# A change to a kernel

A Trainium2 kernel in raw Bass. Each change is traced through the code before it is run; then its result is given, and at the end why.

## The inputs

From the reference program:

~~~python
D_MODEL = 1024
BATCH = 1
SEQ = 512
DEPTH = 2
N_A = max(1, DEPTH // 2)
N_B = DEPTH - N_A
HGRN_HEADS = 8
HGRN_DK = D_MODEL // HGRN_HEADS
HGRN_DV = D_MODEL // HGRN_HEADS
HGRN_FDIM = HGRN_HEADS * HGRN_DK
HGRN_CHUNK = 16
SB_HEADS = 8
SB_HEAD_DIM = 128
SB_DIM = SB_HEADS * SB_HEAD_DIM
SB_QBLOCK = 128
PEER_HEADS = 4
PEER_NKEYS = 128
PEER_N = PEER_NKEYS * PEER_NKEYS
PEER_DK = 256
PEER_TOPK = 16
PEER_TOKEN_BLOCK = 128
NORM_EPS = 1e-6
DEPTH_2 = 1
H_A = 4
DK_A = 128
DV_A = 128
W_A = H_A * DV_A
CONV_W = 4
CHUNK = 64
H_B = 4
R_KV = 128
DV_B = 128
W_B = H_B * DV_B
H_IDX = 8
D_IDX = 64
TOPK_MAX = 256
Q_BLOCK = 128
N_BUCKETS = 32
MAX_EXACT = 16
MAX_DIST = 128
EPS = 1e-6
SPLITS = (3 * W_A, W_A, H_A, H_A, H_B * R_KV, R_KV, W_B, H_IDX * D_IDX, D_IDX, H_IDX)
SPLIT_OFFSETS = (3072 // 2, 2048, 2052, 2056, 2568, 2696, 3208, 3720, 3784)
D_IN = 3792
_drawn_inputs = setup_inputs
def setup_inputs(seed=0):
    out = dict(first_inputs(seed))
    for name, value in second_inputs(seed + 1).items():
        if name != "x":
            out[name + "_2"] = value
    return out
def setup_inputs(seed=0):
    import zlib
    import numpy as np
    out = dict(_drawn_inputs(seed))
    spreads = {}
    factors = {'norm_mix_g': 5.547,
     'norm_ffn_g': 11.333,
     'hgrn_lb_logits': 3.596,
     'hgrn_onorm_g': 7.281,
     'kv_ada_b': 5.399,
     'kv_norm_g': 7.911,
     'final_norm_g': 2.695,
     'b_ada_2': 4.402,
     'g_gdn_2': 27.914,
     'g_kv_2': 8.0,
     'rel_bias_2': 2.828,
     'g_post_2': 10.834}
    for name, (base, spread) in spreads.items():
        noise = np.random.default_rng([zlib.crc32(name.encode()), seed]).standard_normal(out[name].shape)
        drawn = base * np.exp(spread * noise) if base else spread * noise
        out[name] = __import__('jax').numpy.asarray(drawn.astype(out[name].dtype))
    for name, factor in factors.items():
        out[name] = (out[name] * factor).astype(out[name].dtype)
    return out
~~~

## The kernel

This version passes the check below. Parts that the changes do not touch are left out, as marked.

~~~python
import math
from contextlib import ExitStack
import numpy as np
import concourse.bass as bass
from concourse import mybir
P = 128
D = 1024
S = 512
NB = S // P
KT = D // P
NK = 128
NSLOT = 64
HD = 128
EPS = 1e-6
BIG = 1e30
NW = 4
NDIAG = 8
GELU_AT, GATE_AT, DIAG_AT, ADD_AT = 18, 20, 21, 27
# ... lines 19 to 25 stand in the diff
F32 = mybir.dt.float32
I32 = mybir.dt.int32
U32 = mybir.dt.uint32
ADD, SUB, MUL, MAX = ALU.add, ALU.subtract, ALU.mult, ALU.max
SH1, SC1, G1, SH2, SC2, G2 = range(6)
LAYER1, MKV, MA2, NVEC = 6, 12, 14, 17
def constants():
    i = np.arange(P)
    r, c = i[:, None], i[None, :]
    blocks = {}
    def add(name, a):
        blocks[name] = np.ascontiguousarray(np.broadcast_to(a, (P, a.shape[1])), dtype=np.float32)
    def same(n):
        return r // n == c // n
    add("iota16", np.arange(16.0)[None, :])
    add("eps", np.full((P, 1), EPS))
    add("one", np.ones((P, 1)))
    add("lnq", np.full((P, 1), -0.5 * math.log(HD)))
# ... lines 44 to 51 left out
    add("sums", np.concatenate([(r >= 16 * lo) & (r < 16 * hi) for lo, hi in spans], axis=1) * 1.0)
# ... lines 53 to 75 left out
ALWAYS = ("iota16", "eps", "one", "lnq", "ident", "ones")
FOR_HGRN = ("tri16", "after16", "after", "sums", "m16")
FOR_SB = ("ntri", "nones", "keepd", "negd")
FOR_SECOND = ("tri64", "after64", "neg64", "lev0", "lev1", "lev2", "lev3", "lev4", "lev5", "negc")
FOR_BIAS = ("bucket",)
# ... lines 81 to 91 left out
class Engine:
    def __init__(self):
        self.queue, self.work = [], 0
    def wait(self, sem, n=None):
        n = sem.n if n is None else n
        assert n <= sem.n, "a wait for what is not queued yet"
        if n > 0:
            self.queue.append(lambda e: e.wait_ge(sem.handle, n))
    def do(self, fn, inc=None, by=1):
        if inc is None:
# ... lines 102 to 111 left out
class Loader(Engine):
    def dma(self, out, in_, inc):
        return self.do(lambda e: e.dma_start(out, in_), inc, 16)
# ... lines 115 to 149 left out
class Scalar(Engine):
# ... lines 151 to 153 left out
    def act(self, out, a, func, scale=1.0, bias=0.0, accum=None, inc=None):
# ... lines 155 to 161 left out
        if accum is None:
# ... lines 163 to 166 left out
class Tensor(Engine):
# ... lines 168 to 170 left out
    def turn(self, out, a, ident, inc=None):
# ... lines 172 to 179 left out
    def c(self, o, n):
        assert o + n <= self.n
        return self.mem[:, self.off + o:self.off + o + n]
    def r(self, a, b):
        return self.c(0, a * b).rearrange("p (a b) -> p a b", a=a)
    def r4(self, a, b, c):
        return self.c(0, a * b * c).rearrange("p (a b c) -> p a b c", a=a, b=b)
    def part(self, o, n):
        assert o + n <= self.n
        return Tile(self.mem, self.off + o, n)
class Lane:
    def __init__(self, banks, full):
        self.banks, self.full, self.end = banks, full, []
class Kernel:
    def __init__(self, nc, ctx, io):
        self.io = io
        def sem(name):
            return Sem(ctx.enter_context(nc.semaphore(name)))
        self.V, self.A, self.T = Vector(), Scalar(nc), Tensor()
        self.G, self.L = Loader(), Loader()
# ... lines 200 to 207 stand in the diff
        self.s_u = [sem(f"u{k}") for k in range(4)]
        self.s_v = [sem(f"v{k}") for k in range(4)]
        self.s_out = [sem(f"out{k}") for k in range(NB)]
        self.s_wdone = sem("wdone")
        self.nw = 0
        self.s_cact, self.s_gacc, self.s_gsum, self.s_mod = (sem(n) for n in ("cact", "gacc", "gsum", "mod"))
        self.s_bias, self.s_lb = sem("bias"), sem("lb")
        self.s_proj, self.s_gate = sem("proj"), sem("fgate")
        self.s_cols1, self.s_row = sem("cols1"), sem("row")
        self.s_k1, self.s_lf, self.s_ex, self.s_kd, self.s_qd, self.s_kt, self.s_lev, self.s_sc, self.s_state, \
            self.s_og = (sem(n) for n in ("k1", "lf", "ex", "kd", "qd", "kt", "lev", "sc", "state", "og"))
        self.s_res, self.s_hmix, self.s_hend, self.s_fin = (sem(n) for n in ("res", "hmix", "hend", "fin"))
        self.s_rsM, self.s_rsK = sem("rsM"), sem("rsK")
        self.s_hn2, self.s_hT, self.s_qr, self.s_score, self.s_tk, self.s_gexp, self.s_gates, self.s_expert = (
            sem(n) for n in ("hn2", "hT", "qr", "score", "tk", "gexp", "gates", "expert"))
        self.s_dot, self.s_gelu, self.s_wt, self.s_diag, self.s_acc, self.s_vadd, self.s_tail = (
            sem(n) for n in ("dot", "gelu", "wt", "diag", "acc", "vadd", "tail"))
        self.s_dg, self.s_nTa, self.s_nTv, self.s_am, self.s_head, self.s_sp, self.s_spv, self.s_a, self.s_run, \
# ... lines 226 to 234 left out
        self.skew = nc.dram_tensor("skew_rows", (P, 4 * 384), F32, kind="Internal").ap()
    def place(self, ctx, nc):
# ... lines 237 to 247 left out
        self.c_always = tile(19 + 256)
# ... lines 249 to 257 left out
        self.subk = tile(D)
        self.sK = tile(2692)
        self.sM = tile(6688)
        self.c_era, self.scr = self.sM.part(0, 608), self.sM.part(608, 6080)
# ... lines 262 to 264 left out
        self.wuv, self.carry = tile(512), tile(36)
# ... lines 266 to 275 left out
        self.KC, self.VC = big.part(4 * D, NB * D), big.part(8 * D, NB * D)
        self.xa, self.xb = big.part(12 * D, 2 * D), big.part(14 * D, 2 * D)
        o = 4 * D
        self.x2T, o = big.part(o, D), o + D
        self.IQ, self.QB, self.ZA, self.ZB = (big.part(o + k * 512, 512) for k in range(4))
        o += 2048
        self.XC, o = big.part(o, 12 * 131), o + 12 * 131
        self.tm, o = big.part(o, 144), o + 144
        self.CKN, self.CKT, self.IK = (big.part(o + k * S, S) for k in range(3))
        o += 3 * S
        self.toep, o = big.part(o, D), o + D
        self.sD = big.part(o, 16 * D - o)
        assert top <= 53208, top
        self.c_second = self.pair
        self.OA, self.OB = self.subk.part(0, 512), self.subk.part(512, 512)
        self.FG, self.GP = self.G1, self.A2
        self.GS = [self.B2.part(0, 512), self.B2.part(512, 512)]
    def small(self, n):
# ... lines 294 to 307 stand in the diff
    def m(self, vec):
        return self.colv.c(8 * vec, 8)
    def begin(self, lane, *engines):
        for e in engines or (self.V, self.A, self.T):
            for sem, n in lane.end:
                e.wait(sem, n)
    def end(self, lane, *sems):
        lane.end = [(sem, sem.n) for sem in sems]
    def weight(self, src, width=P):
        i = self.nw
        self.nw += 1
        self.L.wait(self.s_wdone, i + 1 - NW)
        tile = self.wtiles[i % NW]
        self.L.dma(tile.c(0, KT * width), src, self.s_w[i % NW])
        self.T.wait(self.s_w[i % NW], 16 * (i // NW + 1))
        return tile.r(KT, width)
# ... lines 324 to 334 stand in the diff
        A.act(self.cact.ap, self.col("c", 0, 16), ACT.Silu, inc=self.s_cact)
        V.wait(self.s_cact)
        T.wait(self.s_cact)
    def bias_rows(self):
        A, T, L = self.A, self.T, self.L
        rb, onehot = self.col("rel_bias")[0:32], self.const["bucket"][0:32]
        rows = self.scr.part(1920, 4 * 384)
        for h in range(4):
            T.mm(self.bank[2 + h][:, 0:384], rb[:, h:h + 1].broadcast_to([32, P]), onehot, True, True,
                 inc=self.K.full)
# ... lines 345 to 352 stand in the diff
            src = bass.AP(tensor=self.skew.tensor, offset=127 + P * (1 - near),
                          ap=[[4 * 384 - 1, P], [384, 4], [1, P]])
# ... lines 355 to 361 stand in the diff
        return len(same), same[-1] if same else -1
    def gemv_load(self):
        i = self.nload
        self.nload += 1
        vec, q, k = self.gemv_chunk(i)
        n, last = self.gemv_before(i)
        self.G.wait(self.s_gacc, 2 * (last + 1))
        self.gloads.append(16 * (n + 1))
        self.G.dma(self.atiles[k].ap, self.io["ada"][4 * vec + q, :, :], self.s_r[k])
    def gemv_add(self, i):
        V = self.V
        vec, q, k = self.gemv_chunk(i)
        c0 = 8 if vec >= MA2 else 0
        acc = self.gacc[vec % 2].ap
        V.wait(self.s_r[k], self.gloads[i])
        for kk in range(2):
            w = self.atiles[k].r(2, D)[:, kk, :]
            c = self.cact.c(c0 + 2 * q + kk, 1)
            if q == 0 and kk == 0:
                V.ts(acc, w, c, MUL, inc=self.s_gacc)
            else:
                V.wait(self.s_gacc)
# ... lines 384 to 390 stand in the diff
                 inc=self.s_gsum if o == 7 else None)
    def gemv_end(self, vec):
# ... lines 393 to 419 stand in the diff
        T, A = self.T, self.A
        for half in range(2):
            bank = self.bank[banks[half]]
            for j in range(4):
                c = 4 * half + j
                n = T.mm(bank[:, j * P:(j + 1) * P], cols[:, c:c + 1].broadcast_to([P, P]), self.const["ident"],
                         j == 0, True, inc=full if j == 3 else None)
            A.wait(full, n)
            A.copy(tile.c(half * 512, 512), bank[:, :], inc=self.s_row)
    def rstd(self, src, junk, r, sem, scale=1.0 / D):
        A = self.A
        A.act(junk, src, ACT.Square, accum=r, inc=sem)
        A.wait(sem)
        A.act(r, r, ACT.Ln, scale=scale, bias=self.const["eps"], inc=sem)
        A.wait(sem)
        A.act(r, r, ACT.Exp, scale=-0.5, inc=sem)
    def lower_bounds(self):
        V, A, T = self.V, self.A, self.T
# ... lines 438 to 458 left out
    def hgrn_gain(self):
        V = self.V
        self.a1 = self.small(8)
        V.wait(self.s_mod, SC1 + 1)
        V.stt(self.a1, self.m(SC1), 1.0, self.col("mix_g", 0, 8), ADD, MUL, inc=self.s_am)
        V.wait(self.s_am)
        self.A.wait(self.s_am)
    def hgrn_rows(self, c0, blocks, x, banks, dst, func):
        T, A = self.T, self.A
        n = len(blocks) * P
        xv = x.r(KT, n)
        for c in range(KT):
            w = self.weight(self.io["hgrn_w_in"][c0 + c, :, :])
# ... lines 472 to 477 left out
            done = self.s_wdone.n
            yield
            A.wait(self.s_wdone, done)
            A.act(self.of_blocks(dst, blocks, c * P), bank[:, 0:n].rearrange("p (a b) -> p a b", b=P), func,
                  inc=self.s_proj)
    def hgrn_heads(self, c0, blocks, x, banks, dst, gain):
        T, A, V = self.T, self.A, self.V
        n = len(blocks) * P
        xv = x.r(KT, n)
        for c in range(KT):
            w = self.weight(self.io["hgrn_w_in"][c0 + c, :, :])
# ... lines 489 to 493 left out
            done = self.s_wdone.n
            yield
            out = self.of_blocks(dst, blocks, c * P)
            A.wait(self.s_wdone, done)
            A.act(out, bank[:, 0:n].rearrange("p (a b) -> p a b", b=P), ACT.Silu, inc=self.s_proj)
            if gain is not None and c % 2:
# ... lines 500 to 514 left out
    def hgrn_project(self, blocks):
        V, A, T, M = self.V, self.A, self.T, self.M
        self.begin(M)
        X = self.scr
        x, lb, om = X.part(0, 2 * D), X.part(2 * D, D), X.part(3 * D, D)
        for e in (A, T):
            e.wait(self.s_x23)
        yield from self.normed_T(blocks, X.part(4 * D, 2 * P), X.part(4 * D + 2 * P, D), [(self.a1, self.m(SH1), x)])
# ... lines 523 to 526 left out
        A.wait(self.s_gacc, 2 * EARLY)
# ... lines 528 to 535 left out
        self.end(M, self.s_proj, self.s_gate)
    def hgrn(self, b):
        V, A, T, M = self.V, self.A, self.T, self.M
        self.begin(M)
        X = self.scr
# ... lines 541 to 583 left out
        for i, k in enumerate((7, 4)):
            T.wait(self.s_ex, ex0 + 6 + i)
            for j in range(4):
                n = T.turn(bank[k][:, j * P:(j + 1) * P], k1.c((4 * i + j) * P, P), self.const["ident"],
# ... lines 588 to 652 left out
        for pr in range(2):
            rows, at = slice(64 * pr, 64 * pr + 32), 64 * pr + 32
            A.copy(scv[rows, :, at:at + 32], bank[4][rows, 0:256].rearrange("p (a b) -> p a b", a=KT), inc=self.s_ex)
# ... lines 656 to 706 left out
        self.end(M, self.s_og)
        yield
    def out_proj(self, blocks, weight, lhs, ready):
        V, T, M = self.V, self.T, self.M
# ... lines 711 to 716 left out
        for c in range(KT):
            w = self.weight(self.io[weight][c, :, :])
# ... lines 719 to 724 left out
            done = self.s_wdone.n
# ... lines 726 to 730 left out
            tmp = self.scr.part((c % 2) * 256, n).r(nb, P)
            g1 = self.G1.c(c * P, P).unsqueeze(1).broadcast_to([P, nb, P])
            V.wait(self.s_wdone, done)
# ... lines 734 to 736 left out
        self.end(M, self.s_hmix)
        yield
    def peer_rows(self, layer, lane, banks):
        V, A, T, L = self.V, self.A, self.T, self.L
        o = LAYER1 * layer
        for sem, n in self.K.end:
            L.wait(sem, n)
        L.dma(self.subk.ap, self.io["subk"][layer, :, :], self.s_subk)
# ... lines 745 to 754 left out
        self.end(lane, self.s_row)
        yield
    def peer_gain(self, layer):
        A, T, K = self.A, self.T, self.K
# ... lines 759 to 762 left out
        self.end(K, self.s_row)
        yield
    def peer_query(self, blocks, layer, hT, qr):
        V, A, T, K = self.V, self.A, self.T, self.K
# ... lines 767 to 770 left out
        for i, b in enumerate(blocks):
# ... lines 772 to 776 left out
            A.wait(self.s_dot, NSLOT * (g - 2))
# ... lines 778 to 788 left out
            for half in range(2):
                T.wait(self.s_hT, self.s_hT.n - 1 + half)
                for j in range(4):
                    f = T.turn(self.bank[2 + half][:, j * P:(j + 1) * P], x.c((4 * half + j) * P, P),
# ... lines 793 to 801 left out
        for c in range(KT):
            w = self.weight(self.io["peer_w_q"][KT * layer + c, :, :])
# ... lines 804 to 808 left out
            done = self.s_wdone.n
            yield
            A.wait(self.s_wdone, done)
            A.copy(qv[:, c, :], bank[:, 0:n], inc=self.s_qr)
        self.end(K, self.s_qr)
    def peer_topk(self, blocks, i, layer, qr):
        V, A, T, K, tk = self.V, self.A, self.T, self.K, self.s_tk
# ... lines 816 to 827 left out
        T.wait(self.s_subk)
        T.wait(self.s_qr)
        for half in range(2):
            for j in range(4):
                hp = 4 * half + j
                n = T.mm(self.bank[2 + half][:, j * P:(j + 1) * P], qv[:, hp, i * P:(i + 1) * P],
                         self.subk.c(hp * P, P), j == 0, True, inc=K.full if j == 3 else None)
# ... lines 835 to 925 left out
        self.end(K, self.s_expert)
# ... lines 927 to 931 left out
    def stream_u(self, ev):
        V, G = self.V, self.G
        g, j = divmod(ev, NSLOT)
# ... lines 935 to 941 left out
        G.gather(buf, self.io["peer_u"], self.ex3[g % 3].i32[:, j:j + 1], self.s_u[s])
        V.wait(self.s_u[s], 16 * (ev // 4 + 1))
        V.dot(buf, buf, self.hn3[g % 3].ap, hid.c(j, 1), inc=self.s_dot)
    def stream_gelu(self, ev):
        A = self.A
        g, j = divmod(ev, NSLOT)
# ... lines 948 to 951 left out
    def stream_weight(self, ev):
        V = self.V
        g, j = divmod(ev, NSLOT)
# ... lines 955 to 959 left out
    def stream_diag(self, ev, on_pe):
        A = self.A
        g, j = divmod(ev, NSLOT)
# ... lines 963 to 972 left out
    def stream_add(self, ev):
        V, G, T = self.V, self.G, self.T
        g, j = divmod(ev, NSLOT)
# ... lines 976 to 982 left out
        G.gather(buf.ap, self.io["peer_v"], self.ex3[g % 3].i32[:, j:j + 1], self.s_v[s])
        engine, n = self.adds[ev]
        if engine == "T":
# ... lines 986 to 989 left out
            for half in range(2):
                T.mm(self.bank[half][:, :], self.diag[n % NDIAG].ap, buf.c(half * 512, 512), j == 0, j == NSLOT - 1,
# ... lines 992 to 1015 left out
        V, A, T, M = self.V, self.A, self.T, self.M
# ... lines 1017 to 1040 left out
    def affine(self, blocks, full, affines):
        V, A, T, M = self.V, self.A, self.T, self.M
        n = len(blocks) * P
        per = 512 // n
        for u, f in enumerate(full):
            (V, A)[u % 2].wait(M.full, f)
            for q in range(per):
                j = u * per + q
                for scale, shift, tile in affines:
                    src, dst = self.bank[4 + u][:, q * n:(q + 1) * n], tile.r(KT, n)[:, j, :]
                    if u % 2 == 0:
                        V.ts2(dst, src, scale[:, j:j + 1], MUL, shift[:, j:j + 1], ADD, inc=self.s_nTv)
                    else:
                        A.act(dst, src, ACT.Identity, scale=scale[:, j:j + 1], bias=shift[:, j:j + 1], inc=self.s_nTa)
            if u % 2:
                yield
        T.wait(self.s_nTv)
        T.wait(self.s_nTa)
# ... lines 1059 to 1061 left out
    def proj_heads(self, x, n, weight, chunks, put):
        T = self.T
        xv = x.r(KT, n)
        for c in chunks:
            w = self.weight(self.io[weight][c, :, :])
            bank = self.bank[4 + self.fills % 4]
            T.wait(self.s_head, self.s_head.n - 3)
            self.fills += 1
            for kt in range(KT):
                T.mm(bank[:, 0:n], w[:, kt, :], xv[:, kt, :], kt == 0, kt == KT - 1,
                     inc=self.s_wdone if kt == KT - 1 else None)
            done = self.s_wdone.n
            yield
            self.A.wait(self.s_wdone, done)
            put(c, bank)
    def mix_gain(self, layer):
        A, T, M = self.A, self.T, self.M
        self.begin(M)
        T.wait(self.s_mod, LAYER1 * layer + G1 + 1)
        A.wait(self.s_hmix)
        self.spread(self.G1, self.m(LAYER1 * layer + G1), [4, 5], M.full)
        self.end(M, self.s_row)
        yield
# ... lines 1085 to 1095 stand in the diff
        for e in (V, self.A):
            e.wait(self.s_am)
    def sb_project(self, blocks):
        V, A, T, M = self.V, self.A, self.T, self.M
        self.begin(M, A, T)
        nb = len(blocks)
        n = nb * P
        for e in (A, T):
            e.wait(self.s_hend, blocks[-1] + 1)
        full = yield from self.turned(blocks, self.scr.part(0, n), self.scr.part(512, D))
        for e in (A, V):
            self.begin(self.K, e)
            self.begin(M, e)
        yield from self.affine(blocks, full, [(self.akv, self.m(MKV), self.xa), (self.aq, self.m(LAYER1 + SH1), self.xb)])
        self.fills = 0
        kc = self.KC.r4(NB, KT, P)
        def put_k(c, bank):
            A.copy(kc[:, blocks[0]:blocks[0] + nb, c, :], bank[:, 0:n].rearrange("p (a b) -> p a b", b=P),
# ... lines 1114 to 1116 left out
        for c in range(KT):
            w = self.weight(self.io["kv_w"][KT + c, :, :])
# ... lines 1119 to 1125 left out
            done = self.s_wdone.n
            yield
            A.wait(self.s_wdone, done)
# ... lines 1129 to 1135 left out
        self.end(M, self.s_head)
    def sb_attend(self, blocks, i):
        V, A, T, M = self.V, self.A, self.T, self.M
# ... lines 1139 to 1143 left out
        X = self.scr
# ... lines 1145 to 1210 left out
                    hd = 4 * half + j
                    n_o = T.mm(o[half][:, j * P:(j + 1) * P], vc[:, n, hd * P:(hd + 1) * P], a[k][half].c(j * P, P),
                               own and j == 0, n == 0, inc=M.full if j == 3 else None)
        yield
        for half in range(2):
            A.wait(M.full, n_o - 1 + half)
            A.copy(ot[:, 4 * half:4 * half + 4, :], o[half][:, :].rearrange("p (a b) -> p a b", a=4), inc=self.s_ot)
        self.end(M, self.s_ot)
        yield
    def second_rows(self):
        A, M = self.A, self.M
        self.begin(M)
        A.wait(self.s_hmix)
        self.spread(self.FG, self.col("final_g"), [4, 5], M.full)
        self.end(M, self.s_row)
        yield
    def second_setup(self):
        V, A, T, L, K = self.V, self.A, self.T, self.L, self.K
# ... lines 1229 to 1235 stand in the diff
        gp, self.ea = self.small(8), self.small(4)
        V.tt(gp, self.m(MA2 + 2), self.col("g_post"), MUL, inc=self.s_cols1)
        T.wait(self.s_cols1)
        A.wait(self.s_hn2)
# ... lines 1240 to 1246 stand in the diff
        self.end(K, self.s_row)
        yield
    def second_project(self, b):
        V, A, T, M = self.V, self.A, self.T, self.M
        self.begin(M)
        X = self.sM
        junk = X.part(0, D)
        r = self.small(1)
        A.wait(self.s_hend, NB + b + 1)
        self.rstd(self.h[b].ap, junk.ap, r, self.s_rsM)
        V.wait(self.s_rsM)
        V.wait(self.s_row)
        V.stt(self.h[b].ap, self.h[b].ap, r, self.FG.ap, MUL, MUL, inc=self.s_fin)
        if b == 0:
            self.a2 = self.small(8)
            V.stt(self.a2, self.m(MA2 + 1), 1.0, self.col("g_pre"), ADD, MUL, inc=self.s_am)
            V.zero(self.carry.ap, inc=self.s_conv)
            self.nGS = 0
# ... lines 1265 to 1277 left out
        for c, width in enumerate((P, 16)):
            w = self.weight(self.io[("w_in_2c", "w_in_2s")[c]][0, :, :], width)
# ... lines 1280 to 1284 left out
            done = self.s_wdone.n
            yield
            A.wait(self.s_wdone, done)
# ... lines 1288 to 1290 left out
        self.end(M, self.s_head)
# ... lines 1292 to 1304 left out
    def second_rest(self, b):
        V, A, T, M = self.V, self.A, self.T, self.M
# ... lines 1307 to 1313 left out
        for _ in range(2):
            step(chunks)
            yield
        for g in range(3):
            tiles = range(4 * g, 4 * g + 4)
            for _ in tiles:
                step(chunks)
# ... lines 1321 to 1362 left out
        self.end(M, self.s_sq, self.s_qk)
    def second_gates(self, b):
        T, A = self.T, self.A
# ... lines 1366 to 1368 left out
        for i, c in enumerate(list(range(24, 28)) + list(range(20, 24))):
            w = self.weight(self.io["w_in_2"][c, :, :])
# ... lines 1371 to 1375 left out
            done = self.s_wdone.n
            yield
            A.wait(self.s_wdone, done)
# ... lines 1379 to 1382 left out
    def gdn_block(self, b):
        V, A, T, M = self.V, self.A, self.T, self.M
# ... lines 1385 to 1394 left out
        beta, g, x, e, ngc, egc, egl, be = (sm[:, 4 * k:4 * k + 4] for k in range(8))
# ... lines 1396 to 1467 left out
        for k, src in ((4, lambda h: mt.c(h * P, P)), (5, lambda h: kn[:, h, :]), (6, lambda h: vn[:, h, :])):
            for h in range(4):
                n = T.turn(bank[k][:, h * P:(h + 1) * P], src(h), ident, inc=full if h == 3 else None)
# ... lines 1471 to 1529 left out
        for c in range(2):
            rows = slice(64 * c, 64 * c + 64)
            old, new = self.GS[self.nGS % 2], self.GS[1 - self.nGS % 2]
            first = self.nGS == 0
            if first:
                V.copy(vnew.ap[rows], u.ap[rows], inc=self.s_kv)
            else:
                T.wait(self.s_s2)
                for h in range(4):
                    n = T.mm(bank[7][rows, h * P:(h + 1) * P], wt.r(4, P)[:, h, rows], old.c(h * P, P), h == 0, True,
                             inc=full if h == 3 else None)
                for h in range(4):
                    T.mm(o[:, h * P + 64 * c:h * P + 64 * c + 64], old.c(h * P, P), qg.r(4, P)[:, h, rows],
# ... lines 1543 to 1545 left out
                V.tt(vnew.ap[rows], u.ap[rows], bank[7][rows, :], SUB, inc=self.s_kv)
            yield
            T.wait(self.s_kv)
            n = heads(4 + c, lambda h: kg.c(h * P, P)[rows], lambda h: vnew.c(h * P, P)[rows])
            for h in range(4):
                n_o = T.mm(o[:, h * P + 64 * c:h * P + 64 * c + 64], vnew.c(h * P, P)[rows], attn.r(4, P)[rows, h, rows],
# ... lines 1552 to 1573 left out
        while b not in self.n_z:
# ... lines 1575 to 1583 left out
        self.end(M, self.s_oa)
        yield
    def dsa_block(self, b):
        V, A, T, K = self.V, self.A, self.T, self.K
# ... lines 1588 to 1604 left out
        n = T.turn(bank[2][:, 0:P], ck, ident, inc=full)
# ... lines 1606 to 1610 left out
        if b > 0:
# ... lines 1612 to 1614 left out
            for hh in range(10):
                if hh < 8:
                    rows = slice(64 * (hh % 2), 64 * (hh % 2) + 64)
                    T.wait(self.s_rl, rl0 + hh - 1)
                    n = T.mm(bank[3 - hh % 2][:, 0:kl], iq[rows, hh // 2, :], self.IK.c(0, kl)[rows], True, True,
# ... lines 1620 to 1638 left out
            for _ in range(16):
# ... lines 1640 to 1643 left out
                step(gates)
# ... lines 1645 to 1655 left out
        while b not in self.n_qb:
# ... lines 1657 to 1707 left out
        for h in range(4):
            n = T.mm(bank[3][:, h * P:(h + 1) * P], self.wuv.c(h * P, P), o.c(h * P, P), h == 0, True,
# ... lines 1710 to 1714 left out
        self.end(K, self.s_ob)
        yield
    def second_out_b(self, b):
# ... lines 1718 to 1720 left out
        self.end(self.K, self.s_wdone)
    def second_out_part(self, c0, o):
        T = self.T
        for c in range(4):
            w = self.weight(self.io["w_out_2"][c0 + c, :, :]).rearrange("p a b -> p (a b)")
# ... lines 1726 to 1729 left out
    def second_out(self, b):
        V, A, T, L, K = self.V, self.A, self.T, self.L, self.K
# ... lines 1732 to 1734 left out
        self.n_two = done = self.s_wdone.n
        y, sm = self.sD.part(0, D), self.sD.c(D, 4)
        for half in range(2):
            A.wait(self.s_wdone, done - 2 + 2 * half)
            A.act(y.c(half * 512, 512), self.bank[2 + half][:, :], ACT.Square, accum=sm[:, half:half + 1], inc=self.s_y2a)
        yield
        V.wait(self.s_y2a)
        V.tt(sm[:, 2:3], sm[:, 0:1], sm[:, 1:2], ADD, inc=self.s_y2)
        A.wait(self.s_y2)
        A.act(sm[:, 3:4], sm[:, 2:3], ACT.Ln, scale=1.0 / D, bias=self.const["eps"], inc=self.s_y2a)
        A.wait(self.s_y2a)
        A.act(sm[:, 3:4], sm[:, 3:4], ACT.Exp, scale=-0.5, inc=self.s_y2a)
        yield
        V.wait(self.s_y2a)
        for half in range(2):
            V.stt(y.c(half * 512, 512), self.bank[2 + half][:, :], sm[:, 3:4], self.GP.c(half * 512, 512), MUL, MUL,
                  inc=self.s_y2)
        V.wait(self.s_y2)
        V.tt(y.ap, y.ap, self.h[b].ap, ADD, inc=self.s_y2)
        L.wait(self.s_y2)
        L.dma(self.io["out"][b * P:(b + 1) * P, :], y.ap, self.s_out[b])
        self.end(K, self.s_out[b])
        yield
# ... lines 1758 to 1764 stand in the diff
        self.T.wait(self.s_row)
        self.spread(om, self.om, [2, 3], self.K.full)
        self.T.wait(self.s_bias)
# ... lines 1768 to 1795 stand in the diff
        run(first)
        self.end(self.K, self.s_proj)
    def hgrn_out(self, blocks):
        return self.out_proj(blocks, "hgrn_w_out", lambda b, kt: self.Gt[b].c(kt * P, P), self.s_og)
    def sb_out(self, blocks):
        ot = self.xa.r4(len(blocks), KT, P)
        return self.out_proj(blocks, "sb_w_out", lambda b, kt: ot[:, b - blocks[0], kt, :], self.s_ot)
    def jobs(self):
        e = NSLOT
        a1, a2 = self.F[1], self.Q[1]
        b1, b2 = Tile(self.big.mem, self.Vt[1].off, 2 * D), Tile(self.big.mem, self.F[2].off, 2 * D)
        M = [("out 0", [], 0, self.hgrn_out([0])),
             ("hgrn 1", [], 0, self.hgrn(1)),
             ("out 1", [], 0, self.hgrn_out([1])),
             ("project 23", [], 0, self.hgrn_project([2, 3])),
             ("hgrn 2", [], 0, self.hgrn(2)),
             ("hgrn 3", [], 0, self.hgrn(3)),
             ("out 23", [], 0, self.hgrn_out([2, 3])),
             ("consts 1", [], 0, self.sb_consts()),
             ("gain1 1", [], 0, self.mix_gain(1))]
        K = [("query 0", ["out 0"], 0, self.peer_query([0], 0, self.F[0], self.Q[0])),
             ("topk 0", [], 0, self.peer_topk([0], 0, 0, self.Q[0])),
             ("gain2 0", [], 0, self.peer_gain(0)),
             ("query 1", ["out 1", "mods"], 0, self.peer_query([1], 0, a1, a2)),
             ("topk 1", [], 0, self.peer_topk([1], 0, 0, a2)),
             ("query 23", ["out 23"], e, self.peer_query([2, 3], 0, b1, b2)),
             ("topk 2", [], 0, self.peer_topk([2, 3], 0, 0, b2)),
             ("topk 3", [], e + ADD_AT, self.peer_topk([2, 3], 1, 0, b2)),
             ("rows 1", [], 0, self.peer_rows(1, self.K, self.K.banks))]
        for first in (0, 2):
            blocks = [first, first + 1]
            nm = f"{first}{first + 1}"
            M += [("sb " + nm, ["topk 3" if first == 0 else "topk 5"], (first + 2) * e + ADD_AT,
                   self.sb_project(blocks)),
                  ("atta " + nm, [], 0, self.sb_attend(blocks, 0)),
                  ("attb " + nm, [], 0, self.sb_attend(blocks, 1)),
                  ("out1 " + nm, [], 0, self.sb_out(blocks))]
            K += [("query1 " + nm, ["out1 " + nm], (first + 3) * e, self.peer_query(blocks, 1, self.xb, self.pair)),
                  (f"topk {4 + first}", [], (first + 2) * e + ADD_AT, self.peer_topk(blocks, 0, 1, self.pair)),
                  (f"topk {5 + first}", [], (first + 3) * e + ADD_AT, self.peer_topk(blocks, 1, 1, self.pair))]
            if first == 0:
                K += [("gain2 1", [], 4 * e + ADD_AT, self.peer_gain(1))]
        M += [("final g", ["query1 23"], 0, self.second_rows())]
        K += [("setup", ["final g"], 0, self.second_setup())]
        for b in range(NB):
            M += [(f"in {b}", [f"dsa {b - 1}"] if b else [], (5 + b) * e + ADD_AT, self.second_project(b)),
                  (f"rest {b}", [], 0, self.second_rest(b)),
                  (f"gdn {b}", [f"two {b - 1}"] if b else ["setup"], 0, self.gdn_block(b))]
# ... lines 1844 to 1857 stand in the diff
                    self.done.add(name)
                    lane.pop(0)
# ... lines 1860 to 1875 stand in the diff
            if ev < n:
                if ev % NSLOT == 0:
                    self.until(ev, f"topk {ev // NSLOT}")
                if ev == 0:
                    self.until(ev, "mods")
                if ev == 0:
                    self.G.wait(self.s_proj, self.n_proj)
                if ev == 2:
                    self.G.wait(self.s_gacc)
                self.stream_u(ev)
            at = ev - GELU_AT
            if 0 <= at < n and at % 16 == 0:
                self.stream_gelu(at)
            at = ev - GATE_AT
            if 0 <= at < n and at % 16 == 0:
                self.stream_weight(at)
            at = ev - DIAG_AT
            if 0 <= at < n:
                j = at % NSLOT
                share = SHARE[at // NSLOT]
                self.stream_diag(at, j in (0, NSLOT - 1) or (j > 1 and int(j * share) > int((j - 1) * share)))
            at = ev - ADD_AT
            if 0 <= at < n:
                self.stream_add(at)
                if at % NSLOT == NSLOT - 1:
                    self.stream_end(at // NSLOT)
            for k in range(3):
                self.advance(ev, k)
        while any(self.lanes):
            for k in range(3):
                self.advance(1 << 30, k, 1)
        for sem in self.s_out:
            self.L.wait(sem)
def step(job, n=1):
    for _ in range(n):
        try:
            next(job)
        except StopIteration:
            return False
    return True
def run(job):
    while True:
        try:
            next(job)
        except StopIteration as end:
            return end.value
def build(nc, io):
    with ExitStack() as ctx:
        k = Kernel(nc, ctx, io)
# ... lines 1925 to 1927 left out
        def _(e):
            k.L.run(e)
# ... lines 1930 to 1941 left out
def lay_out(a):
# ... lines 1943 to 1945 left out
    def cols(v):
        return v.reshape(-1, P).T
    def rows(v):
        return np.broadcast_to(v.reshape(1, -1), (P, v.size))
    o = {}
    o["consts"] = constants()[0]
    o["x"] = a["x"].reshape(S, D)
    colv = [cols(a["ada_b"]), cols(a["kv_ada_b"]), cols(a["b_ada_2"]), cols(a["c"]), cols(a["c_2"]),
            cols(a["norm_mix_g"]), cols(a["norm_ffn_g"]), cols(a["hgrn_lb_logits"]), cols(a["hgrn_onorm_g"]),
            cols(a["kv_norm_g"]), cols(a["final_norm_g"]), cols(a["g_pre_2"]), cols(a["g_post_2"]),
            cols(a["conv_w_2"]), rows(a["a_log_2"]), rows(a["dt_bias_2"]), cols(a["g_gdn_2"]),
            rows(a["g_kv_2"]), np.concatenate([a["rel_bias_2"], np.zeros((P - 32, 4), np.float32)]),
            rows(a["rel_bias_2"][31])]
# ... lines 1959 to 1964 left out
    o["subk"] = a["peer_subkeys"].reshape(2, 8, NK, P).transpose(0, 3, 1, 2).reshape(2, P, D)
# ... lines 1966 to 1971 left out
    qkv, za, ba, aa, qb, ck, zb, iq, ik, iw = np.split(w, [1536, 2048, 2052, 2056, 2568, 2696, 3208, 3720, 3784], axis=1)
# ... lines 1973 to 1978 left out
def kernel(**inputs):
# ... lines 1980 to 1983 left out
    io = {k: nc.dram_tensor(f"in_{k}", v.shape, mybir.dt.from_np(v.dtype), kind="ExternalInput").ap()
          for k, v in arrays.items()}
    io["out"] = nc.dram_tensor("out", (S, D), F32, kind="ExternalOutput").ap()
    build(nc, io)
    r = run_bass_kernel_spmd(nc, [{f"in_{k}": v for k, v in arrays.items()}], core_ids=[0])
    return r.results[0]["out"].reshape(1, S, D)
~~~

## The check

Each version is built for the chip and then run in the instruction-level simulator with its race detector on. The run must end, and the outputs must be finite and agree with the reference within bounds. A version can fail by a data race, a semaphore race, a deadlock, NaN or inf, wrong values, a read of memory that it has not written, or a refusal by the build. The simulator fills memory that was never written with NaN and refuses most reads of bytes that still belong to an earlier tile.

## Change 1, to the kernel above

~~~diff
--- before.py
+++ after.py
@@ -19,7 +19,8 @@
 SHARE = [0.1, 0.3, 0.5, 0.5, 0.5, 0.5, 0.5, 0.5]
 EARLY = 36
 RATE = {"in": 1.5, "rest": 1.5, "gdn": 1.5, "dsa": 1.25, "two": 1.25}
-EVERY = 1, 2, 2
+UNTIL = {0: ((1, 1), (0, 0.5), (2, 0.5)), -1: ((1, 1), (0, 1), (2, 1))}
+ASIDE = 1, 1, 1, 1
 ALU = mybir.AluOpType
 ACT = mybir.ActivationFunctionType
 AX_X = mybir.AxisListType.X
@@ -200,8 +201,8 @@
         self.bank = [ctx.enter_context(nc.psum_tensor(f"ps{k}", [P, 512], F32)) for k in range(8)]
         self.M = Lane([4, 5, 6, 7], sem("mix_full"))
         self.K = Lane([2, 3], sem("key_full"))
-        self.s_cols, self.s_x, self.s_x23, self.s_consts, self.s_subk, self.s_wuv = (
-            sem(n) for n in ("cols", "x", "x23", "consts", "subk", "wuv"))
+        self.s_cols, self.s_x, self.s_x23, self.s_consts, self.s_era, self.s_subk, self.s_wuv = (
+            sem(n) for n in ("cols", "x", "x23", "consts", "era", "subk", "wuv"))
         self.s_skew, self.s_toep = sem("skew"), sem("toep")
         self.s_w = [sem(f"w{k}") for k in range(NW)]
         self.s_r = [sem(f"r{k}") for k in range(5)]
@@ -294,14 +295,14 @@
         o = self.nsmall
         self.nsmall += n
         return self.smalls.c(o, n)
-    def load_consts(self, tile, names):
+    def load_consts(self, tile, names, sem):
         at, o = self.at_all, 0
         lo = at[names[0]][0]
         for k in names:
             assert at[k][0] == lo + o
             self.const[k] = tile.c(o, at[k][1])
             o += at[k][1]
-        self.L.dma(tile.c(0, o), self.io["consts"][:, lo:lo + o], self.s_consts)
+        self.L.dma(tile.c(0, o), self.io["consts"][:, lo:lo + o], sem)
     def col(self, name, k=0, n=None):
         o, w = COLS[name]
         return self.colv.c(o + k, w if n is None else n)
@@ -324,11 +325,10 @@
     def start(self):
         io, A, V, T, L = self.io, self.A, self.V, self.T, self.L
         L.dma(self.colv.ap, io["colv"], self.s_cols)
-        self.load_consts(self.c_always, ALWAYS)
+        self.load_consts(self.c_always, ALWAYS, self.s_consts)
+        self.load_consts(self.scr.part(1536, 384), FOR_BIAS, self.s_consts)
         for b in range(2):
             L.dma(self.h[b].ap, io["x"][b * P:(b + 1) * P, :], self.s_x)
-        self.load_consts(self.scr.part(1536, 384), FOR_BIAS)
-        self.load_consts(self.c_era, FOR_HGRN)
         for e in (V, A, T):
             e.wait(self.s_cols)
             e.wait(self.s_consts)
@@ -345,8 +345,7 @@
         for h in range(4):
             A.wait(self.K.full, h + 1)
             A.copy(rows.c(h * 384, 384), self.bank[2 + h][:, 0:384], inc=self.s_bias)
-        L.wait(self.s_bias)
-        L.dma(self.skew, rows.ap, self.s_skew)
+        return rows
     def bias_load(self):
         self.L.wait(self.s_skew)
         for near in range(2):
@@ -355,7 +354,7 @@
             self.L.dma(self.toep.part(near * 512, 512).r(4, P), src, self.s_toep)
     @staticmethod
     def gemv_chunk(i):
-        vec, q = (i % 2, i // 2) if i < 8 else divmod(i, 4)
+        vec, q = divmod(i, 4)
         return vec, q, i % 5 if i < EARLY else (i - EARLY + 1) % 3
     def gemv_before(self, i):
         same = [j for j in range(i) if self.gemv_chunk(j)[2] == self.gemv_chunk(i)[2]]
@@ -384,7 +383,7 @@
                 V.stt(acc, w, c, acc, MUL, ADD, inc=self.s_gacc)
     def gemv_sum(self, vec):
         T = self.T
-        T.wait(self.s_gacc, 8 * max(2, vec + 1))
+        T.wait(self.s_gacc, 8 * (vec + 1))
         T.wait(self.s_mod, vec - 1)
         for o in range(8):
             T.mm(self.bank[vec % 2][:, o:o + 1], self.gacc[vec % 2].c(o * P, P), self.const["one"], o == 0, True,
@@ -393,27 +392,23 @@
         V = self.V
         V.wait(self.s_gsum, vec + 1)
         V.tt(self.m(vec), self.bank[vec % 2][:, 0:8], self.m(vec), ADD, inc=self.s_mod)
-    def gemv_first(self):
-        self.nload, self.gloads = 0, []
-        for i in range(5):
-            self.gemv_load()
-        for i in range(8):
-            self.gemv_add(i)
-            self.gemv_load()
-        for vec in (SH1, SC1):
-            self.gemv_sum(vec)
-            self.gemv_end(vec)
     def gemvs(self):
         n = 4 * NVEC
-        for i in range(8, n + 4):
+        self.nload, self.gloads = 0, []
+        while self.gemv_before(self.nload)[1] < 0:
+            self.gemv_load()
+        for i in range(n + 4):
+            vec, q = divmod(i, 4)
             if i < n:
                 self.gemv_add(i)
                 while self.nload < n and self.gemv_before(self.nload)[1] <= i:
                     self.gemv_load()
-            vec, q = divmod(i, 4)
-            if vec > 2 and q == 1:
+            if q == 3 and vec < 2:
+                self.gemv_sum(vec)
+                self.gemv_end(vec)
+            if q == 1 and vec > 2:
                 self.gemv_sum(vec - 1)
-            if vec > 2 and q == 3:
+            if q == 3 and vec > 2:
                 self.gemv_end(vec - 1)
             yield
     def spread(self, tile, cols, banks, full):
@@ -1085,11 +1080,11 @@
     def sb_consts(self):
         for sem, n in self.M.end:
             self.L.wait(sem, n)
-        self.load_consts(self.c_era, FOR_SB)
+        self.load_consts(self.c_era, FOR_SB, self.s_era)
         yield
         V = self.V
         for e in (V, self.T):
-            e.wait(self.s_consts)
+            e.wait(self.s_era)
         self.akv, self.aq = self.small(8), self.small(8)
         V.stt(self.akv, self.m(MKV + 1), 1.0, self.col("kv_g"), ADD, MUL, inc=self.s_am)
         V.stt(self.aq, self.m(LAYER1 + SC1), 1.0, self.col("mix_g", 8, 8), ADD, MUL, inc=self.s_am)
@@ -1229,7 +1224,7 @@
         self.begin(K)
         for sem, n in K.end:
             L.wait(sem, n)
-        self.load_consts(self.c_second, FOR_SECOND)
+        self.load_consts(self.c_second, FOR_SECOND, self.s_era)
         L.dma(self.wuv.ap, self.io["w_uv"], self.s_wuv)
         self.bias_load()
         yield
@@ -1240,7 +1235,7 @@
         self.spread(self.GP, gp, K.banks, K.full)
         A.act(self.ea, self.col("a_log"), ACT.Exp, inc=self.s_row)
         for e in (V, A, T):
-            e.wait(self.s_consts)
+            e.wait(self.s_era)
             e.wait(self.s_wuv)
             e.wait(self.s_toep)
         V.wait(self.s_row)
@@ -1758,7 +1753,9 @@
     def prologue(self):
         M, x, blocks = self.M, self.hnT, [0, 1]
         self.start()
-        self.bias_rows()
+        self.lanes, self.done, self.turn, self.owed = [[], [], [("mods", [], 0, self.gemvs())]], set(), 0, [0, 0, 0]
+        self.advance(0, 2, 4)
+        rows = self.bias_rows()
         self.lower_bounds()
         lb, om = self.pair.part(0, D), self.pair.part(D, D)
         self.spread(lb, self.lb, [2, 3], self.K.full)
@@ -1768,28 +1765,29 @@
         for e in (self.A, self.T):
             e.wait(self.s_x)
         full = run(self.turned(blocks, self.scr.part(0, 2 * P), self.scr.part(512, D)))
-        self.gemv_first()
+        self.advance(0, 2, 4)
         self.hgrn_gain()
         run(self.affine(blocks, full, [(self.a1, self.m(SH1), x)]))
         self.T.wait(self.s_row)
-        self.end(M, self.s_nTv, self.s_nTa, self.s_skew)
-        side = self.gemvs()
-        self.side = [("mods", [], 0, side)]
+        self.load_consts(self.c_era, FOR_HGRN, self.s_era)
         for _ in self.hgrn_rows(KT, blocks, x, [2, 3], self.F, ACT.Sigmoid):
-            step(side)
+            self.advance(0, 2, ASIDE[0])
+        self.L.wait(self.s_bias)
+        self.L.dma(self.skew, rows.ap, self.s_skew)
+        self.end(M, self.s_nTv, self.s_nTa, self.s_skew, self.s_era)
         self.hgrn_gates(blocks, lb, om)
         for _ in self.hgrn_heads(0, blocks, x, [2, 3], self.Q, None):
-            step(side)
+            self.advance(0, 2, ASIDE[1])
         self.n_q = self.s_proj.n
         run(self.mix_gain(0))
         run(self.peer_rows(0, M, [6, 7]))
         first = self.hgrn(0)
         for _ in self.hgrn_rows(2 * KT, blocks, x, [2, 3], self.Vt, ACT.Copy):
-            step(side)
+            self.advance(0, 2, ASIDE[2])
             step(first)
         self.n_v = self.s_proj.n
         for _ in self.hgrn_heads(3 * KT, blocks, x, [2, 3], self.Gt, self.col("onorm")):
-            step(side)
+            self.advance(0, 2, ASIDE[3])
         self.n_proj = self.s_proj.n
         for b in (2, 3):
             self.L.dma(self.h[b].ap, self.io["x"][b * P:(b + 1) * P, :], self.s_x23)
@@ -1844,14 +1842,14 @@
             K += [(f"dsa {b}", [f"in {b}"], 0, self.dsa_block(b)),
                   (f"twob {b}", [], 0, self.second_out_b(b)),
                   (f"two {b}", [f"gdn {b}"], 0, self.second_out(b))]
-        return M, K, self.side
+        return M, K
     def advance(self, ev, k, rate=None):
         lane = self.lanes[k]
         if lane:
             name, needs, first, job = lane[0]
             if ev < first or any(x not in self.done for x in needs):
                 return
-            self.owed[k] += RATE.get(name.split()[0], 1) if rate is None else rate
+            self.owed[k] += RATE.get(name, RATE.get(name.split()[0], 1)) if rate is None else rate
             while self.owed[k] >= 1:
                 self.owed[k] -= 1
                 if not step(job):
@@ -1860,16 +1858,14 @@
                     return
     def until(self, ev, name):
         while name not in self.done:
-            for k, every in zip((1, 0, 2), EVERY):
-                if self.turn % every == 0:
-                    self.advance(ev, k, 1)
+            for k, rate in UNTIL.get(ev // NSLOT, UNTIL[-1]):
+                self.advance(ev, k, rate)
             self.turn += 1
             assert self.turn < 10000, name
     def lay_out(self):
         self.prologue()
         self.stream_start()
-        self.done, self.turn, self.owed = set(), 0, [0, 0, 0]
-        self.lanes = self.jobs()
+        self.lanes[0], self.lanes[1] = self.jobs()
         T, V = self.T, self.V
         n = 2 * NB * NSLOT
         for ev in range(n + ADD_AT):
~~~

### Trace

1. The hunks in order.
- `EVERY` gives way to `UNTIL` (rates per lane) and `ASIDE`, four ones.
- A new semaphore `s_era` appears.
- `load_consts` takes a semaphore argument.
- In `start`, the `FOR_BIAS` load moves before the `x` loads and the `FOR_HGRN` load leaves.
- `bias_rows` returns `rows` (scr 1920 to 3456) instead of queueing the `skew` DMA.
- `gemv_chunk` drops the interleave of vecs 0 and 1; `gemv_sum` waits on `8 * (vec + 1)`.
- `gemv_first` is folded into `gemvs`.
- `sb_consts` and `second_setup` use `s_era`.
- `prologue` builds the lanes early, calls `advance(0, 2, 4)` twice, loads the HGRN constants after `affine`, and issues the skew DMA and `end(M, ...)` after the first `hgrn_rows`.
- `jobs` returns two lanes; `advance` looks up the full name in `RATE`; `until` uses rates; `lay_out` keeps lane 2.

2. Can a deadlock arise? `wait` asserts `n <= sem.n`, so each wait names increments already queued. Building order is then a total order that satisfies every printed wait. A shortfall would be a refusal by the assertion, so the hard-coded counts are what need checking.

3. The gemv loop by hand. The first `next` sets `nload = 0` and loads while `gemv_before(nload)[1] < 0`. Chunks 0 to 4 take slots 0 to 4; chunk 5 has slot 0 and last user 0, so five loads go out without a wait.
- i=0: `V.wait(s_r[0], 16)`, a `ts` and an `stt`, making s_gacc 2. Chunk 5 loads after `G.wait(s_gacc, 2)`, with gloads 32. Chunk 6 needs 1 and stops.
- i=3: s_gacc 8. `gemv_sum(0)` waits on 8, exactly four chunks by two; its s_mod wait of -1 queues nothing. `gemv_end(0)` makes s_mod 1.
- i=7: s_gacc 16, `gemv_sum(1)` waits on 16 and 0, bank 1, s_mod 2.
- i=8: the `ts` overwrites gacc[0]. Tensor read it for vec 0, and Vector passed `V.wait(self.s_gsum, 1)` in `gemv_end(0)`.
- i=13: `gemv_sum(2)` waits on 24 of 28 and s_mod 1, so bank 0 has been read. `gemv_end(2)` follows at i=15, before chunk 16 rewrites gacc[0].
- i=36: slot 1, last user 31, loaded after `gemv_add(31)`. Chunk 38: slot 0, last user 35.
- i=69 and 71 do vec 16.
No vec is missed: 0 and 1 by the new branch, 2 to 16 by `vec > 2`.

4. Do the early loads hit memory still in use? The first five G DMAs carry no wait, but neither did they in `gemv_first`: `2 * (last + 1)` with last -1 is 0. They were thus unordered with all the earlier prologue work already, and any alias with what `lower_bounds` or `turned` used would have raced in the passing kernel too. `cact` is ready, because `V.wait(self.s_cact)` ends `start`. Where gacc lies is left out.

5. Are the counts reached where fixed numbers are waited on? The two `advance(0, 2, 4)` calls run i=0..3 and i=4..7. `hgrn_gain` wants s_mod 2, queued at i=7. Sixteen more steps come with the F and Q loops, reaching i=23. `mix_gain(0)` wants 3, queued at i=15. `gemv_end(4)` is at i=23, the same place as before, which serves whatever `peer_rows(0)` waits on. Thirty-six side steps give 44 adds, and `A.wait(self.s_gacc, 2 * EARLY)` needs 36. The steps per yield equal the old `step(side)`.

6. Constants. After `start`, s_consts totals 32 (ALWAYS, BIAS), and all three engines wait on the full sum, so `bucket` is loaded before the bias matmuls. The Trainium skill's DMA page says only the full increment shows that data has landed; 32 for two DMAs is the full count.

7. Who waits on the HGRN load? s_era reaches 16 and stands in `self.end(M, ..., self.s_era)`. `mix_gain(0)` then calls `begin(M)` with no engine list, so Vector, Scalar and Tensor all wait on it. It replaces `lane.end` with s_row, yet those queues have already passed 16. `hgrn(0)` is first stepped in the Vt loop, after that.

Could `hgrn_gates` or `lower_bounds` use these constants earlier? Their lines are left out. The printed arguments are `lb` and `om`, and nothing printed shows such a use. The destination `c_era` is sM 0 to 608, which no printed prologue line touches before.

8. The later s_era loads: `sb_consts` waits on M.end on the loader, then Vector and Tensor wait on 32. `second_setup` loads after waiting on K.end and all three wait on 48. Can the third load fill the count of the second? "setup" needs "final g", which needs "query1 23"; that follows SB work on engines that had waited on 32, and the loader waits on its ends. Each increment is ordered after the wait before it.

9. The delayed skew DMA. Is `rows` overwritten before it? `turned` gets scr 0 to 256 and 512 to 1536. `affine` writes hnT; `hgrn_rows` writes F; the HGRN constants lie below scr. None meets 1920 to 3456. The loader waits on s_bias, all four copies, and s_skew is in the M ends, passed in `begin(M)`. `hgrn_gates` stays after the `end` and before that `begin`; its scratch is unseen, but it had no `begin(M)` between in the old order either. `bias_load` still waits on s_skew before reading DRAM.

10. PSUM. Bias uses banks 2 to 5; the gemv uses 0 and 1 only. `self.T.wait(self.s_bias)` still precedes `turned`, which uses the banks `affine` reads (4 + u). Moving `end(M)` past the F loop matters only to a `begin(M)`, and the F loop works in banks [2, 3] behind `T.wait(self.s_row)`.

11. Scheduling. For group 0 the rates 1, 0.5, 0.5 repeat the old every-second-turn pace. Later groups run M at 1, so M advances sooner against K. Does anything then lose its order? Cross-lane order is held by `needs`, `first` and explicit waits: `sb 01` needs "topk 3" and event 2·64+27=155, after `stream_end(1)` at 154. `until` is called at multiples of 64, and the job gates are tested inside `advance`. `RATE.get(name, ...)` with "mods" gives 1, and the prologue passes a rate anyway. `self.lanes[0], self.lanes[1] = self.jobs()` matches the two returned values, and lane 2 holds the running generator.

12. Weighing. No printed line yields a fault. The riskiest new access is the late HGRN constant load into `c_era`, closed by `self.end(M, ..., self.s_era)` together with the `begin(M)` in `mix_gain(0)`. The residue lies in the unseen bodies of `hgrn_gates` and `lower_bounds`, and in an M/K order exposed by the faster `until`. The likely outcome is a pass, with a data race as the next most likely.

Verdict before the run: it passes the check (chance of passing: 77 in 100).

### Result

The version passed the check.

## Why change 1 passed

A near version failed with a semaphore race:

~~~text
SemaphoreRace: Activation (I-10621) waits for semaphore $105 consts >= 32, which can be met by SP (I-53) (incremented it to 16), SP (I-54) (incremented it to 32) and also by SP (I-54) (incremented it to 32), SP (I-57) (incremented it to 48): on hardware the wait may pass after either.
~~~

From that version to this one (the hunks that bear on the fault; 3 others are left out):

~~~diff
--- before.py
+++ after.py
@@ -202,6 +202,6 @@
         self.M = Lane([4, 5, 6, 7], sem("mix_full"))
         self.K = Lane([2, 3], sem("key_full"))
-        self.s_cols, self.s_x, self.s_x23, self.s_consts, self.s_subk, self.s_wuv = (
-            sem(n) for n in ("cols", "x", "x23", "consts", "subk", "wuv"))
+        self.s_cols, self.s_x, self.s_x23, self.s_consts, self.s_era, self.s_subk, self.s_wuv = (
+            sem(n) for n in ("cols", "x", "x23", "consts", "era", "subk", "wuv"))
         self.s_skew, self.s_toep = sem("skew"), sem("toep")
         self.s_w = [sem(f"w{k}") for k in range(NW)]
@@ -296,5 +296,5 @@
         self.nsmall += n
         return self.smalls.c(o, n)
-    def load_consts(self, tile, names):
+    def load_consts(self, tile, names, sem):
         at, o = self.at_all, 0
         lo = at[names[0]][0]
@@ -303,5 +303,5 @@
             self.const[k] = tile.c(o, at[k][1])
             o += at[k][1]
-        self.L.dma(tile.c(0, o), self.io["consts"][:, lo:lo + o], self.s_consts)
+        self.L.dma(tile.c(0, o), self.io["consts"][:, lo:lo + o], sem)
     def col(self, name, k=0, n=None):
         o, w = COLS[name]
@@ -326,6 +326,6 @@
         io, A, V, T, L = self.io, self.A, self.V, self.T, self.L
         L.dma(self.colv.ap, io["colv"], self.s_cols)
-        self.load_consts(self.c_always, ALWAYS)
-        self.load_consts(self.scr.part(1536, 384), FOR_BIAS)
+        self.load_consts(self.c_always, ALWAYS, self.s_consts)
+        self.load_consts(self.scr.part(1536, 384), FOR_BIAS, self.s_consts)
         for b in range(2):
             L.dma(self.h[b].ap, io["x"][b * P:(b + 1) * P, :], self.s_x)
@@ -1770,10 +1770,10 @@
         run(self.affine(blocks, full, [(self.a1, self.m(SH1), x)]))
         self.T.wait(self.s_row)
-        self.load_consts(self.c_era, FOR_HGRN)
+        self.load_consts(self.c_era, FOR_HGRN, self.s_era)
         for _ in self.hgrn_rows(KT, blocks, x, [2, 3], self.F, ACT.Sigmoid):
             self.advance(0, 2, ASIDE[0])
         self.L.wait(self.s_bias)
         self.L.dma(self.skew, rows.ap, self.s_skew)
-        self.end(M, self.s_nTv, self.s_nTa, self.s_skew, self.s_consts)
+        self.end(M, self.s_nTv, self.s_nTa, self.s_skew, self.s_era)
         self.hgrn_gates(blocks, lb, om)
         for _ in self.hgrn_heads(0, blocks, x, [2, 3], self.Q, None):
~~~

The delicate point is the HGRN constants load, now queued on the loader after the engines' start-up wait has been fixed at two loads. `start` puts ALWAYS and BIAS on `s_consts`, so `e.wait(self.s_consts)` asks for 32. The HGRN load goes out later on the same loader, and no printed loader wait in the prologue holds it until the engines have passed that 32. What keeps it right is `self.load_consts(self.c_era, FOR_HGRN, self.s_era)`: only two DMAs feed `s_consts` at all, so 32 can mean only that both have landed.

The near version wrote `self.load_consts(self.c_era, FOR_HGRN)`, which incremented `s_consts` a third time. Its message shows SP I-53, I-54 and I-57 on `consts`, and Activation's wait for 32 met by either I-53 with I-54 or I-54 with I-57. I-57 is likely the HGRN load, and the wait likely the one in `start`. The deciding rule is in the Trainium skill's DMA page, which says DMAs sharing one semaphore can fill each other's count; the message applies it.

In the passing kernel all three loads came before the wait, which asked for 48. Here the HGRN data has its own count, passed through `self.end(M, self.s_nTv, self.s_nTa, self.s_skew, self.s_era)` and `begin(M)` in `mix_gain(0)`.

On a chip. No chip run of this version is shown, and a pass in the simulator leaves that open.

The trace in hindsight. Step 6 decided it: `s_consts` totals 32 from two loads, and 32 is awaited. Step 7 closed the other half, the wait for 16 on `s_era` through `begin(M)`. Neither asked what the separate semaphore is for: a third increment on `s_consts` filling the 32. Step 8 put that very question, but to later `s_era` loads. The gemv counts recompute: 24 of 28 at i=13, slots 1 and 0 for chunks 36 and 38, 44 adds against 36. Steps 4, 7 and 9 rested partly on left-out lines (where `gacc` lies, `lower_bounds`, `hgrn_gates`); the pass settles those doubts, and the lane order of step 11, for the simulator only.

To carry over. When a DMA is moved past a wait on the semaphore it increments, check whether its increment can stand in for an earlier DMA's in that wait's count. If it can, one cure is to hold the moved DMA back until the wait has passed, another to give it another semaphore, as `s_era` here.
